# A change to a kernel

A Trainium2 kernel in Tile for eight cores. Each change is traced through the code before it is run; then its result is given, and at the end why.

## The inputs

From the reference program:

~~~python
D_MODEL = 2048
BATCH = 1
SEQ = 512
DEPTH = 1
HEAD_DIM = 128
MIX_WIDTH = D_MODEL
N_RET_HEADS = MIX_WIDTH // HEAD_DIM // 2
N_DIFF_HEADS = MIX_WIDTH // HEAD_DIM // 2
RET_DK = HEAD_DIM
RET_DV = HEAD_DIM
RET_WIDTH = N_RET_HEADS * RET_DV
DIFF_DQK = HEAD_DIM // 2
DIFF_DV = HEAD_DIM
DIFF_WIDTH = N_DIFF_HEADS * DIFF_DV
D_FF = 4 * D_MODEL
RET_CHUNK = 128
Q_BLOCK = 128
ROPE_THETA = 500000.0
RET_THETA = 10000.0
DIFF_ROT_DIM = DIFF_DQK // 4
NORM_EPS = 1e-6
GN_EPS = 1e-5
IN_SPLITS = (RET_WIDTH, RET_WIDTH, RET_WIDTH, RET_WIDTH,
             N_DIFF_HEADS * 2 * DIFF_DQK, N_DIFF_HEADS * 2 * DIFF_DQK, DIFF_WIDTH)
IN_WIDTH = sum(IN_SPLITS)
kernel_name = "hybrid_retention_diffattn_block"
_drawn_inputs = setup_float32
def setup_float32(seed: int = 0) -> dict:
    key = jax.random.key(0)
    ks = jax.random.split(key, 18)
    f32 = jnp.float32
    x = jax.random.normal(ks[0], (BATCH, SEQ, D_MODEL), f32)
    c = jax.random.normal(ks[1], (BATCH, D_MODEL), f32)
    w_ada = jax.random.normal(ks[2], (DEPTH, D_MODEL, 6 * D_MODEL), f32) * (0.5 * D_MODEL ** -0.5)
    b_ada = jax.random.normal(ks[3], (DEPTH, 6 * D_MODEL), f32) * 0.02
    norm1_w = 1.0 + 0.05 * jax.random.normal(ks[4], (DEPTH, D_MODEL), f32)
    norm2_w = 1.0 + 0.05 * jax.random.normal(ks[5], (DEPTH, D_MODEL), f32)
    w_in = jax.random.normal(ks[6], (DEPTH, D_MODEL, IN_WIDTH), f32) * D_MODEL ** -0.5
    ret_gn_w = 1.0 + 0.05 * jax.random.normal(ks[7], (DEPTH, RET_WIDTH), f32)
    diff_lq1 = 0.1 * jax.random.normal(ks[8], (DEPTH, DIFF_DQK), f32)
    diff_lk1 = 0.1 * jax.random.normal(ks[9], (DEPTH, DIFF_DQK), f32)
    diff_lq2 = 0.1 * jax.random.normal(ks[10], (DEPTH, DIFF_DQK), f32)
    diff_lk2 = 0.1 * jax.random.normal(ks[11], (DEPTH, DIFF_DQK), f32)
    diff_subln_w = 1.0 + 0.05 * jax.random.normal(ks[12], (DEPTH, DIFF_WIDTH), f32)
    w_out = jax.random.normal(ks[13], (DEPTH, MIX_WIDTH, D_MODEL), f32) * MIX_WIDTH ** -0.5
    w_mlp1 = jax.random.normal(ks[14], (DEPTH, D_MODEL, D_FF), f32) * D_MODEL ** -0.5
    w_mlp2 = jax.random.normal(ks[15], (DEPTH, D_FF, D_MODEL), f32) * D_FF ** -0.5
    final_norm_w = 1.0 + 0.05 * jax.random.normal(ks[16], (D_MODEL,), f32)
    return {"x": x, "c": c, "w_ada": w_ada, "b_ada": b_ada, "norm1_w": norm1_w,
            "norm2_w": norm2_w, "w_in": w_in, "ret_gn_w": ret_gn_w,
            "diff_lq1": diff_lq1, "diff_lk1": diff_lk1, "diff_lq2": diff_lq2,
            "diff_lk2": diff_lk2, "diff_subln_w": diff_subln_w, "w_out": w_out,
            "w_mlp1": w_mlp1, "w_mlp2": w_mlp2, "final_norm_w": final_norm_w}
def setup_float32(seed=0):
    import zlib
    import numpy as np
    out = dict(_drawn_inputs(seed))
    spreads = {}
    factors = {'norm1_w': 3.733,
     'ret_gn_w': 8.0,
     'diff_lq1': 5.977,
     'diff_lk1': 64.0,
     'diff_lq2': 64.0,
     'diff_subln_w': 32.2,
     'norm2_w': 8.0,
     'diff_lk2': 8.0}
    for name, (base, spread) in spreads.items():
        noise = np.random.default_rng([zlib.crc32(name.encode()), seed]).standard_normal(out[name].shape)
        drawn = base * np.exp(spread * noise) if base else spread * noise
        out[name] = __import__('jax').numpy.asarray(drawn.astype(out[name].dtype))
    for name, factor in factors.items():
        out[name] = (out[name] * factor).astype(out[name].dtype)
    return out
def setup_inputs():
    return {k: jnp.asarray(v).astype(jnp.bfloat16) for k, v in setup_float32(0).items()}
~~~

## The kernel

This version passes the check below. Parts that the changes do not touch are left out, as marked.

~~~python
import math
import ml_dtypes
import numpy as np
import concourse.bass as bass
from concourse import mybir
BF = mybir.dt.bfloat16
F32 = mybir.dt.float32
ALU = mybir.AluOpType
ACTF = mybir.ActivationFunctionType
AX = mybir.AxisListType
CORES = [list(range(8))]
ALL = ("core_a", "core_b", "hbm")
D = 2048
T = 512
KT = 16
# ... lines 16 to 24 left out
def _tables():
    p = np.arange(128)
    ident = np.eye(128, dtype=np.float64)
# ... lines 28 to 36 left out
    mask = np.where(p[None, :] > p[:, None], -1e30, 0.0)
# ... lines 38 to 49 left out
    tab = np.concatenate(
        [perm_d, mask, cos_d, sin_d, sel, perm_r, np.cos(ang_r), np.sin(ang_r)], axis=1
# ... lines 52 to 58 left out
    return b(ident), b(tab), jsum, b(dec.reshape(8 * 128, T))
def kernel(tc, ins, outs):
# ... lines 61 to 66 left out
    pid = nc.sync.partition_id()
    x, out = ins["x"], outs[0]
    V, A, P, S = nc.vector, nc.scalar, nc.gpsimd, nc.sync
    E = mybir.EngineType
    with contextlib.ExitStack() as st:
        cp = st.enter_context(tc.sbuf_pool(name="const", bufs=1))
        wp = st.enter_context(tc.sbuf_pool(name="wts", bufs=1))
# ... lines 74 to 80 stand in the diff
        ada2_r = cp.tile([128, 8, 48], F32, name="ada2_r")
        ada3_r = cp.tile([128, 8, 16], F32, name="ada3_r")
        rs_r = [cp.tile([128, D], BF, name=f"rs_r{t}") for t in range(4)]
        xr = [cp.tile([128, 8, 512], BF, name=f"xr{g}") for g in range(2)]
        og = [
            xr[t // 2][:].rearrange("p r f -> p (r f)")[:, (t % 2) * 2048 : (t % 2) * 2048 + 2048].rearrange(
                "p (r f) -> p r f", r=8
            )
            for t in range(4)
# ... lines 90 to 96 stand in the diff
        )
        sems = list(cc.sems)
        nhalf = cp.tile([128, 4], F32, name="nhalf")
        V.memset(nhalf[:], -0.5)
        def rsqrt(dst, src, mul, eps):
            V.tensor_scalar(dst, src, mul, eps, ALU.mult, ALU.add)
            P.tensor_tensor(dst, dst, nhalf[:, 0 : dst.shape[1]], ALU.pow)
        def exchange(dst, src, **pat):
            s = sems.pop(0)
            inc = cc.remote_dma_broadcast_einops(dst, src, remote_sem=s, **pat)
            cc.wait_inc(s, inc, acquire=[dst])
        last = {}
        def mm(*a, **k):
            last["pe"] = nc.tensor.matmul(*a, **k)
            return last["pe"]
        def after(load, on):
            tc.add_manual_dep(
                load.ins,
                on.ins.name,
                mybir.DependencyInfo(mybir.DependencyClass.Sync, mybir.DependencyReason.DATA),
                reason="pace",
            )
        def weave(chain, filler):
            for need in chain:
                while need > 0:
                    got = next(filler, None)
                    if got is None:
                        break
                    need -= got
        def drain(filler):
            for _ in filler:
                pass
        cT = cp.tile([128, 2], BF, name="cT")
        const = cp.tile([128, 256], BF, name="const")
        ident = const[:, 0:128]
        v1 = cp.tile([96, 128], BF, name="v1")
        v2 = cp.tile([34, 128], BF, name="v2")
        xo = cp.tile([128, 4, 256], BF, name="xo")
        def w8(name, *shape):
            return wp.tile([128, *shape], BF, name=name, tag="w8", bufs=9)
        wada = {}
        def load_ada(i, c, eng=S):
            if c == 0:
                wada[i] = w8(f"wada{i}", 2, D)
            return eng.dma_start(
                out=wada[i][:, :, c * 1024 : (c + 1) * 1024],
                in_=ins["w_ada"][0, :, i * D + c * 1024 : i * D + (c + 1) * 1024].rearrange("(k p) n -> p k n", p=128),
            )
        A.dma_start(out=cT[:], in_=ins["c"][0, :].rearrange("(k p) -> p k", p=128))
        A.dma_start(out=const[:], in_=const_d[:, :])
        load_ada(0, 0, A)
        for t in range(4):
            S.dma_start(
                out=xo[:, t, :],
                in_=x[0, bass.ds(pid * 16 + t * 128, 16), :].rearrange("q (a c) -> a q c", a=8),
# ... lines 152 to 155 left out
        S.dma_start(out=v2[0:16, :], in_=ins["norm1_w"][0, :].rearrange("(k p) -> k p", p=128))
        S.dma_start(out=v1[:], in_=ins["b_ada"][0, :].rearrange("(k p) -> k p", p=128))
        S.dma_start(out=v2[16:32, :], in_=ins["norm2_w"][0, :].rearrange("(k p) -> k p", p=128))
        S.dma_start(out=v2[32:33, :], in_=ins["ret_gn_w"][0:1, :])
        S.dma_start(out=v2[33:34, :], in_=ins["diff_subln_w"][0:1, :])
        cth = cp.tile([128, 2], F32, name="cth")
        A.activation(cth[:], cT[:], ACTF.Tanh, scale=0.5)
        cs2 = cp.tile([128, 2], F32, name="cs2")
        V.scalar_tensor_tensor(cs2[:], cth[:], 1.0, cT[:], ALU.add, ALU.mult)
        cs = cp.tile([128, 2], BF, name="cs")
        V.tensor_scalar(cs[:], cs2[:], 0.5, None, ALU.mult)
# ... lines 167 to 169 left out
        for t in range(4):
            junk = small("junk", 256, BF, 4)
            if t % 2 == 0:
                A.activation(junk[:], xo[:, t, :], ACTF.Square, accum_out=ssq[:, t : t + 1])
            else:
                V.scalar_tensor_tensor(
                    junk[:], xo[:, t, :], 1.0, xo[:, t, :], ALU.mult, ALU.mult, accum_out=ssq[:, t : t + 1]
                )
        pj0 = bank("pj0", "X")
# ... lines 179 to 223 stand in the diff
                        mm(
                            pa[:, ci * 16 + t : ci * 16 + t + 1],
                            wada[i][:, k, t * 128 : (t + 1) * 128],
                            cs[:, k : k + 1],
                            start=(k == 0),
                            stop=(k == 1),
                        )
# ... lines 231 to 234 left out
            last[f"part{name}"] = V.tensor_copy(part[:], pa[:, 0:n])
            last[f"partt{name}"] = part
        def ada_exchange(name, recv):
            exchange(recv[:], last[f"partt{name}"][:], repeat="R p f -> S p R f")
        def ada_mod(name, recv, base):
            n = recv.shape[2]
            mod = cp.tile([128, n], F32, name=f"mod{name}")
            V.tensor_reduce(mod[:], recv[:].rearrange("p r t -> p t r"), AX.X, ALU.add)
            V.tensor_tensor(mod[:], mod[:], badat[:, base : base + n], ALU.add)
            return mod
        drain(ada_mm([0, 1], "1"))
        pv1 = bank("pv1", "X", BF)
        nc.tensor.transpose(pv1[:, 0:96], v1[:], ident[0:96, 0:96])
        nc.tensor.transpose(pv1[:, 128:162], v2[:], ident[0:34, 0:34])
# ... lines 249 to 260 stand in the diff
        perm_d, mask = tabd[:, 0:128], tabd[:, 128:256]
        perm_r = tabr[:, 0:128]
        sel = [tabd[:, 1280 + 32 * i : 1280 + 32 * (i + 1)] for i in range(2)]
        cos_t = {"d": tabd[:, 256:768], "r": tabr[:, 128:640]}
        sin_t = {"d": tabd[:, 768:1280], "r": tabr[:, 640:1152]}
# ... lines 266 to 276 stand in the diff
        fw = cp.tile([128, 256], BF, name="fw")
        S.dma_start(
            out=fw[:],
            in_=ins["final_norm_w"][:].rearrange("(a c) -> a c", a=8).unsqueeze(1).broadcast_to([8, 16, 256]),
        )
        qkT = wp.tile([128, 2, 2, T], BF, name="qkT")
        vtm = wp.tile([128, 4, 2, 128], BF, name="vtm")
# ... lines 284 to 292 stand in the diff
                    sh1[:, kt : kt + 1],
# ... lines 294 to 327 stand in the diff
            A.copy(q[:].rearrange("p a n -> p (a n)"), pqb[kind, g][:])
            qa = sp.tile([128, 2, 256], BF, name="qa", tag="b1k", bufs=10)
# ... lines 330 to 353 stand in the diff
            lp = cp.tile([128, 2, 64], F32, name="lp")
            V.tensor_tensor(lp[:, 0, :], lqk[:, 0, :], lqk[:, 1, :], ALU.mult)
            V.tensor_tensor(lp[:, 1, :], lqk[:, 2, :], lqk[:, 3, :], ALU.mult)
            ls = cp.tile([128, 2], F32, name="ls")
            V.tensor_reduce(ls[:], lp[:], AX.X, ALU.add)
            le = cp.tile([128, 2], F32, name="le")
            A.activation(le[:], ls[:], ACTF.Exp)
            nlam = cp.tile([128, 1], F32, name="nlam")
            V.scalar_tensor_tensor(nlam[:], le[:, 1:2], -0.2, le[:, 0:1], ALU.add, ALU.subtract)
            V.scalar_tensor_tensor(lam_l[:, 0:1], nlam[:], -1.0, nlam[:], ALU.mult, ALU.max)
            V.tensor_scalar(lam_l[:, 0:1], lam_l[:, 0:1], 1.0, None, ALU.max)
            V.reciprocal(lam_l[:, 1:2], lam_l[:, 0:1])
            V.tensor_tensor(lam_l[:, 2:3], nlam[:], lam_l[:, 1:2], ALU.mult)
            V.tensor_tensor(lam_l[:, 3:4], lam_l[:, 1:2], lam_l[:, 1:2], ALU.mult)
            V.tensor_scalar(lam_l[:, 3:4], lam_l[:, 3:4], 1e-5, 1e-35, ALU.mult, ALU.max)
            V.tensor_scalar(lam_l[:, 4:5], lam_l[:, 0:1], 1e-19, 1e17, ALU.mult, ALU.min)
            V.tensor_tensor(lam_l[:, 4:5], lam_l[:, 4:5], lam_l[:, 4:5], ALU.mult)
            V.tensor_scalar(gnw[:, 0:1], vec[:, 32:33], 0.5, None, ALU.mult)
            V.tensor_scalar(gnw[:, 1:2], vec[:, 33:34], 0.8, None, ALU.mult)
        yTs = {}
        def get_yT(g):
            if g not in yTs:
                yTs[g] = sp.tile([128, 2, 2, 128], BF, name="yT", tag="yT", bufs=2)
# ... lines 377 to 415 stand in the diff
                V.tensor_scalar(pex[it, 1][:, 0:n], pex[it, 1][:, 0:n], rc[:, 1:2], None, ALU.mult)
                aa = sp.tile([128, 512], BF, name="aa", tag="b1k", bufs=10)
                V.scalar_tensor_tensor(
# ... lines 419 to 425 stand in the diff
                    nc.tensor.transpose(pt[:, j * 128 : (j + 1) * 128], at[it][:, j * 128 : (j + 1) * 128], ident)
# ... lines 427 to 433 stand in the diff
                for j in range(it + 1):
                    mm(
                        pd[:, tl * 128 : tl * 128 + 128],
                        atT[it][:, j * 128 : (j + 1) * 128],
                        vtm[:, j, 1, :],
                        start=(j == 0 and tl == 0),
                        stop=(j == it),
                        skip_group_check=True,
                    )
            yds = small("yds", 256, F32, 1)
            A.copy(yds[:], pd[:, 0:256])
            for tl in range(2):
                jk = small("jk", 128)
                y_ = yds[:, tl * 128 : tl * 128 + 128]
                V.scalar_tensor_tensor(jk[:], y_, 1.0, y_, ALU.mult, ALU.mult, accum_out=sq[:, tl : tl + 1])
            ok = small("ok", 2)
            V.tensor_scalar(ok[:], sq[:], lam_l[:, 4:5], 3.4028235, ALU.mult, ALU.is_le)
            rsqrt(sq[:], sq[:], 1.0 / 128, lam_l[:, 3:4])
            V.tensor_tensor(sq[:], sq[:], ok[:], ALU.mult)
            yd = small("yd", 256, BF)
# ... lines 454 to 460 stand in the diff
            A.activation(
                get_yT(g)[:, 1, :, :].rearrange("p t n -> p (t n)"), pz[:, 0:256], ACTF.Copy, scale=gnw[:, 1:2]
            )
            yield 0
        def retention(g):
            tiles = (2 * g, 2 * g + 1)
            stl = []
            for j in range(2 * g + 2):
                i0 = max(j * 128, g * 256)
                n = (g + 1) * 256 - i0
                pst = bank("pst", "X")
                mm(
                    pst[:, 0:n],
                    qkT[:, 0, 1, j * 128 : (j + 1) * 128],
                    qkT[:, 0, 0, i0 : i0 + n],
# ... lines 476 to 485 stand in the diff
                    i0, s_ = stl[j]
                    mm(
                        py[:, tl * 128 : tl * 128 + 128],
                        s_[:, it * 128 - i0 : it * 128 - i0 + 128],
                        vtm[:, j, 0, :],
                        start=(j == 0 and tl == 0),
                        stop=(j == it),
                        skip_group_check=True,
                    )
            mv = small("mv", 4)
            for tl, it in enumerate(tiles):
                bs = small("bs", 6)
                V.bn_stats(bs[:], py[:, tl * 128 : tl * 128 + 128])
                V.bn_aggr(mv[:, 2 * tl : 2 * tl + 2], bs[:])
            rr = small("rr", 2)
            mv2 = mv[:].rearrange("p (t v) -> p t v", v=2)
            rsqrt(rr[:], mv2[:, :, 1], 1.0, 1e-5)
            nm = small("nm", 2)
            V.scalar_tensor_tensor(nm[:], mv2[:, :, 0], -1.0, rr[:], ALU.mult, ALU.mult)
            yn = small("yn", 256, BF)
            for tl, it in enumerate(tiles):
                y_ = yn[:, tl * 128 : tl * 128 + 128]
                A.activation(
# ... lines 509 to 528 stand in the diff
                        V.tensor_copy(sb[:, j * 512 : (j + 1) * 512], po[:])
                    else:
                        last["osb"] = A.copy(sb[:, j * 512 : (j + 1) * 512], po[:])
                    if j < 3:
                        yield 530
                exchange(rs_r[2 * g + tl][:], sb[:], rearrange="R (S q) c -> S (R q) c")
                yield 530
        rows = {}
        def bcast_rows(mod, base, name):
            rb = cp.tile([128, 2, 128], BF, name=f"rb{name}")
            for c in range(2):
                V.tensor_copy(
                    rb[:, c, :].rearrange("p (a q) -> p a q", q=16),
                    mod[:, base : base + 16].rearrange("p (a c) -> p c a", c=2)[:, c].unsqueeze(2).broadcast_to([128, 8, 16]),
                )
            return rb
        def row_mm(rbs):
            pg = bank("pg", "Z")
            for i, rb in enumerate(rbs):
                for c in range(2):
                    for j in range(4):
                        mm(
                            pg[32 * j : 32 * j + 32, i * 256 + c * 128 : i * 256 + c * 128 + 128],
                            rb[:, c, 32 * j : 32 * j + 32],
                            ident,
# ... lines 554 to 558 left out
            A.copy(r[:], pg[:, 0 : 256 * len(rbs)])
            return r
        def gather_sum(ts):
            ps = bank("gsum", "Z")
            for i, t in enumerate(ts):
                for h in range(2):
                    for j in range(4):
                        mm(
                            ps[32 * j : 32 * j + 32, i * 256 : i * 256 + 256],
                            sel[h],
                            rs_r[t][:, j * 512 + h * 256 : j * 512 + h * 256 + 256],
# ... lines 570 to 572 left out
                            skip_group_check=True,
                        )
            return ps
        x1 = cp.tile([128, 4, 256], F32, name="x1")
        def mid(g):
            t2 = slice(2 * g, 2 * g + 2)
            ps = gather_sum((2 * g, 2 * g + 1))
            g1row = rows["r"][:, 0:256].unsqueeze(1).broadcast_to([128, 2, 256])
            V.tensor_tensor(x1[:, t2, :], ps[:].rearrange("p (t c) -> p t c", t=2), g1row, ALU.mult)
            V.tensor_tensor(x1[:, t2, :], x1[:, t2, :], xo[:, t2, :], ALU.add)
            sq = small("sqm", 2)
            for i in range(2):
                junk = small("junk", 256, BF, 4)
                if i == 0:
                    A.activation(junk[:], x1[:, 2 * g, :], ACTF.Square, accum_out=sq[:, 0:1])
                else:
                    x_ = x1[:, 2 * g + 1, :]
                    V.scalar_tensor_tensor(junk[:], x_, 1.0, x_, ALU.mult, ALU.mult, accum_out=sq[:, 1:2])
            yield 2300
            pj = bank("pj", "Z")
            mm(pj[:, 0:2], jsum[:], sq[:], start=True, stop=True)
            rr = small("rrm", 2)
            rsqrt(rr[:], pj[:, 0:2], 1.0 / D, 1e-6)
            xn = sp.tile([128, 512], BF, name="xn", tag="b1k", bufs=10)
# ... lines 597 to 602 left out
            pt = bank("pxn", "Z", BF)
            xs = sp.tile([128, 512], BF, name="xs", tag="b1k", bufs=10)
            for i in range(2):
                for c in range(2):
                    o = i * 256 + c * 128
                    nc.tensor.transpose(pt[:, o : o + 128], xn[:, o : o + 128], ident)
                V.tensor_tensor(
                    kt_view(xs, i),
                    pt[:, i * 256 : i * 256 + 256].rearrange("p (c a q) -> p c a q", c=2, q=16),
                    rows["sh2"].rearrange("p (a c) -> p c a", c=2).unsqueeze(3).broadcast_to([128, 2, 8, 16]),
                    ALU.add,
                )
            exchange(xr[g][:], xs[:], repeat="R p f -> S p R f")
            yield 0
        w1, w2 = [], []
        def load_w1(k):
            if k % 4 == 0:
                w1.append(w8(f"w1_{k}", 4, 1024))
            return S.dma_start(
                out=w1[-1][:, k % 4 : k % 4 + 2, :],
                in_=ins["w_mlp1"][0, k * 128 : (k + 2) * 128, :].rearrange("(k p) n -> p k n", p=128),
            )
        def load_w2(k):
            if k % 2 == 0:
                w2.append(w8(f"w2_{k}", 2, D))
            return S.dma_start(out=w2[-1][:, k % 2, :], in_=ins["w_mlp2"][0, k * 128 : (k + 1) * 128, :])
        uTs = {}
        def mlp1(g):
            uT = uTs[g] = wp.tile([128, 8, 256], BF, name="uT", tag="h", bufs=2)
            for i in range(4):
                pu = bank("pu", "Y")
                for f in range(2):
                    ft = 2 * i + f
                    for kt in range(KT):
                        mm(
                            pu[:, f * 256 : f * 256 + 256],
                            w1[kt // 4][:, kt % 4, ft * 128 : (ft + 1) * 128],
                            xr[g][:, :, kt * 32 : kt * 32 + 32],
                            start=(f == 0 and kt == 0),
                            stop=(kt == KT - 1),
                            skip_group_check=True,
                        )
                        if kt % 4 == 3 and (f, kt) != (1, KT - 1):
                            yield 530
                rl = sp.tile([128, 512], F32, name="rl", tag="f2k", bufs=2)
                A.activation(rl[:], pu[:], ACTF.Relu)
                for f in range(2):
                    perm = lambda ap: ap.rearrange("p (R t q) -> p R t q", t=2, q=16)
                    V.tensor_tensor(
                        uT[:, 2 * i + f, :].rearrange("p (t R q) -> p R t q", t=2, q=16),
                        perm(rl[:, f * 256 : f * 256 + 256]),
                        perm(pu[:, f * 256 : f * 256 + 256]),
                        ALU.mult,
                    )
                yield 530
        G2 = cp.tile([128, D], BF, name="G2")
        def g2_rows(mod):
            g2b = wp.tile([128, 16, 128], BF, name="g2b")
            V.tensor_copy(g2b[:], mod[:].unsqueeze(2).broadcast_to([128, 16, 128]))
            yield 2200
            for j in range(4):
                pg2 = bank("pg2", "Y")
                for c4 in range(4):
                    mm(pg2[:, c4 * 128 : (c4 + 1) * 128], g2b[:, 4 * j + c4, :], ident, start=True, stop=True)
                A.copy(G2[:, j * 512 : (j + 1) * 512], pg2[:])
                yield 1000
        def mlp2(t):
# ... lines 670 to 692 stand in the diff
            z = small("z", 256)
            V.tensor_tensor(z[:], ps[:, 0:256], x1[:, t, :], ALU.add)
            junk = small("junk", 256, BF, 4)
            sq = small("sqf", 1)
            A.activation(junk[:], z[:], ACTF.Square, accum_out=sq[:])
            yield 1500
            pj = bank("pj", "Z")
            mm(pj[:, 0:1], jsum[:], sq[:], start=True, stop=True)
            rr = small("rrf", 1)
            rsqrt(rr[:], pj[:, 0:1], 1.0 / D, 1e-6)
            o = small("o", 256, BF)
            V.scalar_tensor_tensor(o[:], z[:], rr[:], fw[:], ALU.mult, ALU.mult)
            exchange(og[t], o[:], repeat="R p f -> S p R f")
            for a in range(8):
                S.dma_start(
                    out=out[0, t * 128 : (t + 1) * 128, 256 * a : 256 * a + 256].rearrange("(R q) c -> q R c", q=16),
# ... lines 709 to 711 left out
        now, ev = 0, {}
        chains, stream, units = [], [], []
        state = {"load": 0, "exch": -10000}
        def seq(*gens):
            for g_ in gens:
                yield from g_
        def spawn(chain, delay=0):
            chains.append([now + delay, chain])
        def step_loads():
            if units and now - state["load"] >= 1650 and now - state["exch"] >= 1200:
                d = units.pop(0)()
                after(d, last["pe"])
                state["load"] = now
        def run():
            nonlocal now
            while chains or stream:
                ready = [c for c in chains if c[0] <= now]
                if ready:
                    c = min(ready, key=lambda c: c[0])
                    need = next(c[1], None)
                    now += 250
                    if need is None:
                        chains.remove(c)
                    else:
                        c[0] = now + need
                    step_loads()
                    continue
                for f in stream:
                    if f[0] is None or ev.get(f[0], 1e12) <= now:
                        got = next(f[1], None)
                        if got is None:
                            stream.remove(f)
                        else:
                            now += got
                        step_loads()
                        break
                else:
                    ts = [c[0] for c in chains] + [t for t in ev.values() if t > now]
                    assert ts, (stream, ev)
                    now = min(ts)
        def flag(name, delay=0):
            ev[name] = now + delay
            return
            yield
# ... lines 756 to 759 left out
        def mark_exchange():
            state["exch"] = now
            return
            yield
        def rows2():
            mod2 = ada_mod("2", ada2_r, 32)
            rows["sh2"] = mod2[:, 16:32]
            a2 = cp.tile([128, 16], F32, name="a2")
            V.scalar_tensor_tensor(a2[:], mod2[:, 32:48], 1.0, vec[:, 16:32], ALU.add, ALU.mult)
            rbs = [bcast_rows(mod2, 0, "g1"), bcast_rows(a2, 0, "a2")]
            yield 1300
            rows["r"] = row_mm(rbs)
# ... lines 772 to 779 stand in the diff
            load_ada(i, 1)
        units += [lambda k=k: load_w1(k) for k in range(0, KT, 2)]
        late = [lambda c=c: load_ada(5, c) for c in range(2)] + [lambda k=k: load_w2(k) for k in range(8)]
        def interleave(ga, gb, lag):
            for kt in range(KT):
                yield next(ga)
                if kt >= lag:
                    yield next(gb)
# ... lines 788 to 819 stand in the diff
                flag("rs1", 3000),
                call(lambda: spawn(seq(wait_for("rs1"), wait_for("ag0"), mid(1), mark_exchange(), flag("ag1", 4000), call(units.extend, late)))),
            )],
            ["ag0", seq(mlp1(0), flag("u0"))],
            ["u0", seq(
                ada_mm([5], "3"),
                call(ada_exchange, "3", ada3_r),
                call(lambda: spawn(seq(g2_chain(), flag("g2")), 3000)),
            )],
            ["ag1", seq(mlp1(1), flag("u1"))],
        ]
        for t in range(4):
            stream.append(["g2", seq(mlp2(t), call(lambda t=t: spawn(final(t), 4500)))])
        def g2_chain():
            yield from g2_rows(ada_mod("3", ada3_r, 80))
        run()
~~~

## The check

Each version is built for the chip and then run in the instruction-level simulator with its race detector on. The run must end, and the outputs must be finite and agree with the reference within bounds. A version can fail by a data race, a semaphore race, a deadlock, NaN or inf, wrong values, a read of memory that it has not written, or a refusal by the build. The simulator fills memory that was never written with NaN and refuses most reads of bytes that still belong to an earlier tile. Tile gives a tile its slot at its first write; tiles of one tag take their slots in the order in which the code first writes them, while other ready work may be reordered; a deadlock over slots is found when the kernel is built.

## Change 1, to the kernel above

~~~diff
--- before.py
+++ after.py
@@ -74,7 +74,7 @@
         sp = st.enter_context(tc.sbuf_pool(name="work", bufs=2))
         pp = st.enter_context(tc.psum_pool(name="ps", bufs=4))
         def bank(name, tag, dt=F32):
-            return pp.tile([128, 512 if dt == F32 else 1024], dt, name=name, tag=tag, bufs=2 if tag == "Z" else 3)
+            return pp.tile([128, 512 if dt == F32 else 1024], dt, name=name, tag=tag, bufs=4 if tag == "X" else 2)
         def small(name, n, dt=F32, bufs=2):
             return sp.tile([128, n], dt, name=name, tag=name, bufs=bufs)
         ada1_r = cp.tile([128, 8, 32], F32, name="ada1_r")
@@ -90,7 +90,7 @@
         ]
         shared = [ada1_r, ada2_r, ada3_r, *rs_r, *xr]
         cc = st.enter_context(
-            tc.collective(replica_groups=CORES, shared_outs=[t[:] for t in shared], sems=19)
+            tc.collective(replica_groups=CORES, shared_outs=[t[:] for t in shared], sems=20)
         )
         st.enter_context(
             tc.manual_schedule(engines={E.PE, E.DVE, E.Activation, E.Pool, E.SP})
@@ -179,45 +179,45 @@
         mm(pj0[:, 0:4], jsum[:], ssq[:], start=True, stop=True)
         rs0 = cp.tile([128, 4], F32, name="rs0")
         rsqrt(rs0[:], pj0[:, 0:4], 1.0 / D, 1e-6)
-        xn0 = cp.tile([128, 4, 256], BF, name="xn0")
+        xn0 = [sp.tile([128, 512], BF, name="xn0", tag="b1k", bufs=10) for _ in range(2)]
         for t in range(4):
-            V.tensor_scalar(xn0[:, t, :], xo[:, t, :], rs0[:, t : t + 1], None, ALU.mult)
+            V.tensor_scalar(xn0[t // 2][:, t % 2 * 256 : t % 2 * 256 + 256], xo[:, t, :], rs0[:, t : t + 1], None, ALU.mult)
         px = bank("px", "X", BF)
         for t in range(4):
             for c in range(2):
                 nc.tensor.transpose(
-                    px[:, t * 256 + c * 128 : t * 256 + c * 128 + 128], xn0[:, t, c * 128 : c * 128 + 128], ident
+                    px[:, t * 256 + c * 128 : t * 256 + c * 128 + 128], xn0[t // 2][:, t % 2 * 256 + c * 128 : t % 2 * 256 + c * 128 + 128], ident
                 )
         def kt_view(xs, t):
             return xs[:].rearrange("p (a c t q) -> p t c a q", c=2, t=2, q=16)[:, t]
-        xs0 = [cp.tile([128, 512], BF, name=f"xs0{g}") for g in range(2)]
-        for t in range(4):
+        xs0 = [sp.tile([128, 512], BF, name="xs0", tag="b1k", bufs=10) for _ in range(2)]
+        def xs_evac(t, eng):
             src = px[:, t * 256 : t * 256 + 256].rearrange("p (c a q) -> p c a q", c=2, q=16)
-            if t % 2 == 0:
-                V.tensor_copy(kt_view(xs0[t // 2], t % 2), src)
-            else:
-                last[f"xs{t // 2}"] = A.copy(kt_view(xs0[t // 2], t % 2), src)
+            return eng(kt_view(xs0[t // 2], t % 2), src)
+        xs_evac(0, V.tensor_copy)
+        last["xs0"] = xs_evac(1, A.copy)
         exchange(xr[0][:], xs0[0][:], repeat="R p f -> S p R f")
         win = {"d": [], "r": []}
         def load_win(kind, k0, n, on=None):
             lo, hi = (4, 7) if kind == "d" else (0, 4)
-            for k in range(k0, k0 + n):
-                if k % 8 == 0:
-                    win[kind].append(w8(f"win{kind}{k}", 8, hi - lo, 128))
+            if k0 % 8 == 0:
+                win[kind].append(w8(f"win{kind}{k0}", 8, hi - lo, 128))
+            yield
+            for g_ in range(lo, hi):
                 d = S.dma_start(
-                    out=win[kind][-1][:, k % 8],
-                    in_=ins["w_in"][0, k * 128 : (k + 1) * 128, :].rearrange("p (g n) -> p g n", g=7)[
-                        :, lo:hi, bass.ds(pid * 128, 128)
-                    ],
+                    out=win[kind][k0 // 8][:, k0 % 8 : k0 % 8 + n, g_ - lo, :],
+                    in_=ins["w_in"][0, k0 * 128 : (k0 + n) * 128, bass.ds(pid * 128 + g_ * 1024, 128)].rearrange(
+                        "(k p) n -> p k n", p=128
+                    ),
                 )
                 if on is not None:
                     after(d, on)
                     on = None
-        load_win("d", 0, 2, last["xs0"])
+                yield
         badat = cp.tile([128, 96], F32, name="badat")
         vec = cp.tile([128, 34], F32, name="vec")
         def ada_mm(chunks, name):
-            pa = bank(f"pa{name}", "Y")
+            pa = bank(f"pa{name}", "Z")
             for ci, i in enumerate(chunks):
                 for t in range(16):
                     for k in range(2):
@@ -249,12 +249,16 @@
         V.tensor_copy(badat[:], pv1[:, 0:96])
         V.tensor_copy(vec[:], pv1[:, 128:162])
         ada_exchange("1", ada1_r)
-        exchange(xr[1][:], xs0[1][:], repeat="R p f -> S p R f")
         mod1 = ada_mod("1", ada1_r, 0)
         sh1 = mod1[:, 0:16]
         a1 = cp.tile([128, 16], F32, name="a1")
         V.scalar_tensor_tensor(a1[:], mod1[:, 16:32], 1.0, vec[:, 0:16], ALU.add, ALU.mult)
-        load_win("d", 2, 14, last["part1"])
+        def pull(gen, n=100):
+            for _ in range(n):
+                if next(gen, gen) is gen:
+                    break
+        for k in range(0, KT, 4):
+            pull(load_win("d", k, 4, last["part1"] if k == 0 else None))
         tabd = cp.tile([128, 1344], BF, name="tabd")
         tabr = cp.tile([128, 1152], BF, name="tabr")
         S.dma_start(out=tabd[:], in_=tab_d[:, 0:1344])
@@ -266,11 +270,14 @@
         lqk = cp.tile([128, 4, 64], BF, name="lqk")
         for i, n in enumerate(("diff_lq1", "diff_lk1", "diff_lq2", "diff_lk2")):
             S.dma_start(out=lqk[:, i, :], in_=ins[n][0:1, :].broadcast_to([128, 64]))
-        load_win("r", 0, 14)
+        lr = [load_win("r", k, 8) for k in (0, 8)]
+        for l in lr:
+            pull(l, 3)
         S.dma_start(out=tabr[:], in_=tab_d[:, 1344:2496])
         dec = cp.tile([128, T], BF, name="dec")
         S.dma_start(out=dec[:], in_=dec_d[bass.ds(pid * 128, 128), :])
-        load_win("r", 14, 2)
+        for l in lr:
+            pull(l)
         wout = wp.tile([128, 2, D], BF, name="wout")
         for h in range(2):
             S.dma_start(out=wout[:, h, :], in_=ins["w_out"][0, bass.ds(pid * 128 + h * 1024, 128), :])
@@ -284,9 +291,9 @@
         sg = wp.tile([128, 4, 128], BF, name="sg")
         pqb, pvb = {}, {}
         hT = [wp.tile([128, KT, 256], BF, name=f"hT{g}", tag="h", bufs=2) for g in range(2)]
-        def modulate(g):
-            for kt in range(KT):
-                V.tensor_scalar(
+        def modulate(g, k0, k1):
+            for kt in range(k0, k1):
+                last["mod"] = V.tensor_scalar(
                     hT[g][:, kt, :].rearrange("p (t R q) -> p R t q", t=2, q=16),
                     xr[g][:, :, kt * 32 : kt * 32 + 32].rearrange("p R (t q) -> p R t q", t=2),
                     a1[:, kt : kt + 1],
@@ -294,34 +301,45 @@
                     ALU.mult,
                     ALU.add,
                 )
-        def qkv(kind, g):
+        def qk_mm(kind, g, kt):
+            if kt == 0:
+                pqb[kind, g] = bank("pq", {"d0": "X", "d1": "Y", "r0": "Z", "r1": "Y"}[f"{kind}{g}"])
+            for s in range(2):
+                mm(
+                    pqb[kind, g][:, s * 256 : s * 256 + 256],
+                    win[kind][kt // 8][:, kt % 8, s, :],
+                    hT[g][:, kt, :],
+                    start=(kt == 0 and s == 0),
+                    stop=(kt == KT - 1),
+                    skip_group_check=True,
+                )
+        def v_mm(kind, g, kt):
             nv = 128 if kind == "d" else 256
-            tag = {"d0": "X", "d1": "Y", "r0": "Z", "r1": "Y"}[f"{kind}{g}"]
-            pq = pqb[kind, g] = bank("pq", tag)
-            pv_ = pvb[kind, g] = bank("pvt", tag)
+            if kt == 0:
+                pvb[kind, g] = bank("pvt", {"d0": "X", "d1": "Y", "r0": "Z", "r1": "Y"}[f"{kind}{g}"])
+            for t in range(2):
+                mm(
+                    pvb[kind, g][:, t * nv : t * nv + nv],
+                    hT[g][:, kt, t * 128 : t * 128 + 128],
+                    win[kind][kt // 8][:, kt % 8, 2:, :].rearrange("p g n -> p (g n)"),
+                    start=(kt == 0 and t == 0),
+                    stop=(kt == KT - 1),
+                    skip_group_check=True,
+                )
+        def qkv_d(g):
             for kt in range(KT):
-                rhs = hT[g][:, kt, :]
-                w = win[kind][kt // 8][:, kt % 8]
-                for s in range(2):
-                    mm(
-                        pq[:, s * 256 : s * 256 + 256],
-                        w[:, s, :],
-                        rhs,
-                        start=(kt == 0 and s == 0),
-                        stop=(kt == KT - 1),
-                        skip_group_check=True,
-                    )
-                for t in range(2):
-                    mm(
-                        pv_[:, t * nv : t * nv + nv],
-                        rhs[:, t * 128 : t * 128 + 128],
-                        w[:, 2:, :].rearrange("p g n -> p (g n)"),
-                        start=(kt == 0 and t == 0),
-                        stop=(kt == KT - 1),
-                        skip_group_check=True,
-                    )
-                yield 394 if kind == "d" else 524
-        def evac_qkv(kind, g):
+                qk_mm("d", g, kt)
+                v_mm("d", g, kt)
+                yield 394
+        def qk_r(g):
+            for kt in range(KT):
+                qk_mm("r", g, kt)
+                yield 262
+        def v_r(g):
+            for kt in range(KT):
+                v_mm("r", g, kt)
+                yield 262
+        def evac_qk(kind, g):
             h = "rd".index(kind)
             gs = slice(g * 256, (g + 1) * 256)
             q = sp.tile([128, 2, 256], BF, name="qs", tag="b1k", bufs=10)
@@ -330,24 +348,23 @@
             qb = sp.tile([128, 2, 256], BF, name="qb", tag="b1k", bufs=10)
             V.tensor_tensor(qa[:], q[:], cos_t[kind][:, gs].unsqueeze(1).broadcast_to([128, 2, 256]), ALU.mult)
             V.tensor_tensor(qb[:], q[:], sin_t[kind][:, gs].unsqueeze(1).broadcast_to([128, 2, 256]), ALU.mult)
-            t2 = slice(2 * g, 2 * g + 2)
-            pv_ = pvb[kind, g]
             if kind == "d":
-                A.copy(vtm[:, t2, 1, :], pv_[:, 0:256].rearrange("p (t n) -> p t n", t=2))
-            yield 1100
+                A.copy(vtm[:, 2 * g : 2 * g + 2, 1, :], pvb["d", g][:, 0:256].rearrange("p (t n) -> p t n", t=2))
+            yield 1900
             pr = bank("pr", "X")
             mm(pr[:], ident, qa[:].rearrange("p a n -> p (a n)"), start=True, stop=False)
             mm(pr[:], perm_r if kind == "r" else perm_d, qb[:].rearrange("p a n -> p (a n)"), start=False, stop=True)
             A.copy(qkT[:, h, 0, gs], pr[:, 0:256])
             V.tensor_copy(qkT[:, h, 1, gs], pr[:, 256:512])
-            if kind == "r":
-                v4 = pv_[:].rearrange("p (t s n) -> p t s n", t=2, s=2)
-                A.copy(vtm[:, t2, 0, :], v4[:, :, 0, :])
-                th = small("th", 256)
-                th3 = th[:].rearrange("p (t n) -> p t n", t=2)
-                A.activation(th3, v4[:, :, 1, :], ACTF.Tanh, scale=0.5)
-                V.scalar_tensor_tensor(sg[:, t2, :], th3, 1.0, v4[:, :, 1, :], ALU.add, ALU.mult)
-            yield 900
+            yield 1200
+        def evac_v(g):
+            t2 = slice(2 * g, 2 * g + 2)
+            v4 = pvb["r", g][:].rearrange("p (t s n) -> p t s n", t=2, s=2)
+            A.copy(vtm[:, t2, 0, :], v4[:, :, 0, :])
+            th = small("th", 256, F32, 1)
+            th3 = th[:].rearrange("p (t n) -> p t n", t=2)
+            A.activation(th3, v4[:, :, 1, :], ACTF.Tanh, scale=0.5)
+            V.scalar_tensor_tensor(sg[:, t2, :], th3, 1.0, v4[:, :, 1, :], ALU.add, ALU.mult)
         lam_l = cp.tile([128, 5], F32, name="lam_l")
         gnw = cp.tile([128, 2], F32, name="gnw")
         def lam_vectors():
@@ -377,39 +394,45 @@
             return yTs[g]
         def diff_attention(g):
             tiles = (2 * g, 2 * g + 1)
-            sums, pex, at, atT = {}, {}, {}, {}
+            sums, mx, pss, pex, at, atT = {}, {}, {}, {}, {}, {}
             for it in tiles:
                 n = (it + 1) * 128
-                sums[it] = small("sums", 2)
-                mx = small("mx", 2)
-                pss = []
+                sums[it], mx[it] = small("sums", 2), small("mx", 2)
+                joint = n <= 256
                 for c in range(2):
-                    ps = bank("pss", "X")
+                    if c == 0 or not joint:
+                        ps = bank("pss", "X")
+                    o = n * c if joint else 0
+                    pss[it, c] = ps[:, o : o + n]
                     cs_ = slice(64 * c, 64 * c + 64)
                     mm(
-                        ps[:, 0:n],
+                        ps[:, o : o + n],
                         qkT[cs_, 1, 0, it * 128 : (it + 1) * 128],
                         qkT[cs_, 1, 1, 0:n],
-                        start=True,
+                        start=(c == 0 or not joint),
                         stop=False,
                         skip_group_check=True,
                     )
-                    mm(ps[:, n - 128 : n], ident, mask, start=False, stop=True, skip_group_check=True)
-                    V.reduce_max(mx[:, c : c + 1], ps[:, 0:n], AX.X)
-                    pss.append(ps)
-                V.tensor_scalar(mx[:], mx[:], -0.125, None, ALU.mult)
+                    mm(ps[:, o + n - 128 : o + n], ident, mask, start=False, stop=True, skip_group_check=True)
+                    if not joint:
+                        V.reduce_max(mx[it][:, c : c + 1], ps[:, 0:n], AX.X)
+                if joint:
+                    V.reduce_max(mx[it][:], ps[:, 0 : 2 * n].rearrange("p (c n) -> p c n", c=2), AX.X)
+                V.tensor_scalar(mx[it][:], mx[it][:], -0.125, None, ALU.mult)
                 for c in range(2):
                     pe = sp.tile([128, 512], BF, name="pe", tag="b1k", bufs=10)
                     A.activation(
                         pe[:, 0:n],
-                        pss[c][:, 0:n],
+                        pss[it, c],
                         ACTF.Exp,
-                        bias=mx[:, c : c + 1],
+                        bias=mx[it][:, c : c + 1],
                         scale=0.125,
                         accum_out=sums[it][:, c : c + 1],
                     )
                     pex[it, c] = pe
-                yield 1000
+                yield 300
+            for it in tiles:
+                n = (it + 1) * 128
                 rc = small("rc", 2)
                 V.reciprocal(rc[:], sums[it][:])
                 V.tensor_tensor(rc[:], rc[:], lam_l[:, 1:3], ALU.mult)
@@ -419,7 +442,7 @@
                     aa[:, 0:n], pex[it, 0][:, 0:n], rc[:, 0:1], pex[it, 1][:, 0:n], ALU.mult, ALU.add
                 )
                 at[it] = aa
-            yield 1500
+            yield 2800 if g == 0 else 4600
             for it in tiles:
                 pt = bank("pt", "X", BF)
                 for j in range(it + 1):
@@ -427,7 +450,7 @@
                 n = (it + 1) * 128
                 atT[it] = sp.tile([128, 512], BF, name="at", tag="b1k", bufs=10)
                 A.copy(atT[it][:, 0:n], pt[:, 0:n])
-                yield 400
+                yield 700
             pd = bank("pd", "X")
             sq = small("sq", 2)
             for tl, it in enumerate(tiles):
@@ -454,7 +477,7 @@
             for tl in range(2):
                 src = yds[:, tl * 128 : tl * 128 + 128]
                 V.tensor_scalar(yd[:, tl * 128 : tl * 128 + 128], src, sq[:, tl : tl + 1], None, ALU.mult)
-            yield 3000
+            yield 3600
             pz = bank("pz", "X", BF)
             for tl in range(2):
                 nc.tensor.transpose(pz[:, tl * 128 : tl * 128 + 128], yd[:, tl * 128 : tl * 128 + 128], ident)
@@ -476,10 +499,13 @@
                     start=True,
                     stop=True,
                 )
-                s_ = sp.tile([128, 256], BF, name="st", tag="st", bufs=4)
+                s_ = sp.tile([128, 256], BF, name="st", tag="st", bufs=6)
                 V.tensor_tensor(s_[:, 0:n], pst[:, 0:n], dec[:, i0 - j * 128 : i0 - j * 128 + n], ALU.mult)
                 stl.append((i0, s_))
-            yield 1000
+            yield 1300 if g == 0 else 2200
+            yield from wait_for(f"vg{g}")
+            evac_v(g)
+            yield 500
             py = bank("py", "X")
             for tl, it in enumerate(tiles):
                 for j in range(it + 1):
@@ -509,20 +535,20 @@
                     y_, py[:, tl * 128 : tl * 128 + 128], ACTF.Identity, bias=nm[:, tl : tl + 1], scale=rr[:, tl : tl + 1]
                 )
             V.tensor_tensor(yn[:], yn[:], sg[:, 2 * g : 2 * g + 2, :].rearrange("p t n -> p (t n)"), ALU.mult)
-            yield 3300
+            yield 4100
             pz = bank("pz", "X", BF)
             for tl in range(2):
                 nc.tensor.transpose(pz[:, tl * 128 : tl * 128 + 128], yn[:, tl * 128 : tl * 128 + 128], ident)
             A.activation(
                 get_yT(g)[:, 0, :, :].rearrange("p t n -> p (t n)"), pz[:, 0:256], ACTF.Copy, scale=gnw[:, 0:1]
             )
-            yield 500
+            yield 600
         def outproj(g):
             yT = yTs[g]
             for tl in range(2):
                 sb = sp.tile([128, D], BF, name="osb", tag="osb", bufs=2)
                 for j in range(4):
-                    po = bank("po", "Y")
+                    po = bank("po", "XY"[g])
                     for h in (1, 0):
                         mm(po[:], yT[:, h, tl, :], wout[:, h, j * 512 : (j + 1) * 512], start=(h == 1), stop=(h == 0))
                     if j == 1:
@@ -670,23 +696,31 @@
             uT = uTs[t // 2]
             tl = t % 2
             sb = sp.tile([128, D], BF, name="msb", tag="osb", bufs=2)
+            tail = t == 3
             for j in range(4):
                 po = bank("pm", "Y")
-                for ft in range(8):
-                    mm(
-                        po[:],
-                        uT[:, ft, tl * 128 : tl * 128 + 128],
-                        w2[ft // 2][:, ft % 2, j * 512 : (j + 1) * 512],
-                        start=(ft == 0),
-                        stop=(ft == 7),
-                    )
-                    if ft % 2 == 1 and ft < 7:
-                        yield 530
-                js = slice(j * 512, (j + 1) * 512)
-                V.tensor_tensor(sb[:, js], po[:], G2[:, js], ALU.mult)
+                width = 256 if tail and j == 3 else 512
+                for o in range(0, 512, width):
+                    for ft in range(8):
+                        mm(
+                            po[:, o : o + width],
+                            uT[:, ft, tl * 128 : tl * 128 + 128],
+                            w2[ft // 2][:, ft % 2, j * 512 + o : j * 512 + o + width],
+                            start=(ft == 0 and o == 0),
+                            stop=(ft == 7),
+                            skip_group_check=True,
+                        )
+                        if ft % 2 == 1 and ft < 7:
+                            yield 530
+                    js = slice(j * 512 + o, j * 512 + o + width)
+                    V.tensor_tensor(sb[:, js], po[:, o : o + width], G2[:, js], ALU.mult)
+                if tail and j in (1, 3):
+                    hs = slice((j - 1) * 512, (j + 1) * 512)
+                    exchange(rs_r[t][:, hs], sb[:, hs], rearrange="R (S q) c -> S (R q) c")
                 if j < 3:
                     yield 530
-            exchange(rs_r[t][:], sb[:], rearrange="R (S q) c -> S (R q) c")
+            if not tail:
+                exchange(rs_r[t][:], sb[:], rearrange="R (S q) c -> S (R q) c")
             yield 530
         def final(t):
             ps = gather_sum((t,))
@@ -772,8 +806,12 @@
         def wait_for(name):
             while ev.get(name, 1e12) > now:
                 yield 200
-        modulate(0)
-        modulate(1)
+        modulate(0, 0, 4)
+        for t in (2, 3):
+            after(xs_evac(t, A.copy), last["mod"])
+        exchange(xr[1][:], xs0[1][:], repeat="R p f -> S p R f")
+        modulate(0, 4, KT)
+        modulate(1, 0, KT)
         lam_vectors()
         for i in (2, 3, 4):
             load_ada(i, 0)
@@ -788,32 +826,32 @@
             for _ in ga:
                 pass
         def stream_qkv():
-            da, db = qkv("d", 0), qkv("d", 1)
+            da, db = qkv_d(0), qkv_d(1)
             yield from interleave(da, db, 5)
-            spawn(seq(evac_qkv("d", 0), diff_attention(0), flag("d0")))
+            spawn(seq(evac_qk("d", 0), diff_attention(0), flag("d0")))
             yield from db
-            spawn(seq(evac_qkv("d", 1), wait_for("d0"), diff_attention(1), flag("d1")))
-            ra = qkv("r", 0)
-            for _ in range(7):
-                yield next(ra)
-            rb = qkv("r", 1)
-            for _ in range(7, KT):
-                yield next(ra)
-                yield next(rb)
-            for _ in ra:
-                pass
-            spawn(seq(evac_qkv("r", 0), retention(0), flag("r0"), wait_for("d0"), flag("att0")))
-            yield from rb
-            spawn(seq(evac_qkv("r", 1), wait_for("r0"), retention(1), wait_for("d1"), flag("att1")))
+            spawn(seq(evac_qk("d", 1), wait_for("d0"), diff_attention(1), flag("d1")))
+            yield from qk_r(0)
+            spawn(seq(evac_qk("r", 0), retention(0), flag("r0"), wait_for("d0"), flag("att0")))
+            yield from v_r(0)
+            flag_now("vg0")
+            yield from qk_r(1)
+            spawn(seq(evac_qk("r", 1), wait_for("r0"), retention(1), wait_for("d1"), flag("att1")))
+            yield from v_r(1)
+            flag_now("vg1")
+        def flag_now(name, delay=0):
+            ev[name] = now + delay
+        ev["ada2"] = 34000
+        state["load"] = 36000
         stream += [
-            [None, stream_qkv()],
             ["att0", seq(outproj(0), mark_exchange(), flag("rs0", 3000))],
-            [None, seq(
+            ["ada2", seq(
                 ada_mm([2, 3, 4], "2"),
                 call(ada_exchange, "2", ada2_r),
                 mark_exchange(),
                 call(lambda: spawn(seq(rows2(), wait_for("rs0"), mid(0), mark_exchange(), flag("ag0", 3500)), 2500)),
             )],
+            [None, stream_qkv()],
             ["att1", seq(
                 outproj(1),
                 mark_exchange(),
~~~

### Trace

1. The diff, in order.
- `bank`: PSUM tags X/Y/Z from 3/3/2 to 4/2/2 banks.
- `sems` 19 to 20.
- `xn0`, `xs0` move to tag `b1k` (1 KiB, 10 slots); `xs_evac` splits the evacuation of `px`.
- `load_win` becomes a generator, one DMA per column group; `pull` drives it.
- `ada_mm` uses Z. The xr[1] exchange moves behind `modulate(0, 0, 4)`.
- `qkv` is split into `qkv_d`, `qk_r`, `v_r`; `evac_v` runs inside `retention`, `th` 2 to 1 buffer, `st` 4 to 6.
- `diff_attention`: both score halves share one bank when n <= 256.
- `outproj(0)` uses X. `mlp2(3)` splits its last bank and its exchange.
- The stream order, `ada2` at 34000, flags `vg0`/`vg1`.

2. Banks: 4+2+2 = 8, against 3+3+2 = 8 before. The Trainium skill gives eight 2 KiB banks, so the pool fits exactly.

3. Semaphores. Exchanges: xr0, ada1, xr1, ada2, ada3 = 5; `outproj` 4; `mid` 2; `mlp2` 3+2 = 5; `final` 4. The sum is 20, and `sems.pop(0)` has 20 entries, one per exchange. No semaphore is shared by two exchanges.

4. SBUF: -2 KiB (`xn0`), -2 KiB (`xs0`), -1 KiB (`th`), +1 KiB (`st`, two of 512 B). Usage falls.

5. `px`. The transposes write all 1024 bf16 columns. t=0 is read by DVE, t=1 by ACT, t=2,3 by ACT behind `last["mod"]`. Can ACT wait for itself? `modulate(0, 0, 4)` needs `a1`, which comes from the ada1 exchange and pv1, all traced before. Until then X holds pj0, px, pv1: three of four. `xs0[1]` is first written by t=2 and completed by t=3, before its exchange reads it. `modulate(1, 0, KT)` follows the exchange's acquire of xr[1]. Closed.

6. `load_win`. k0 = 0, 4, 8, 12: tiles are made at 0 and 8, and `win[kind][k0 // 8]` gives 0, 0, 1, 1. Destination `[:, 0:4 or 4:8, g_-4, :]` is [128,4,128]; the source column is `pid*128 + g_*1024`, equal to group g_, offset pid*128 of the old view. For "r", `pull(l, 3)` makes the tile and issues groups 0 and 1; the second pull issues groups 2 and 3. `next(gen, gen) is gen` ends a spent generator. The w8 order is wada0, wada1, wind0, wind8, winr0, winr8, wada2..4: nine slots, nine tiles. All nine are loaded before their matmuls are traced.

7. Matmul groups of qkv. `pqb` and `pvb` are opened at kt==0 with start only on the first half; the second half finds cleared bits and overwrites, as the Trainium skill (PSUM) states for the zero region. The halves use disjoint columns.

8. The tracing loop: can two polling chains starve the streams? A poll costs 250 and asks for 200, so two pollers stay ready in turn. That loops for ever if both wait on stream work. By hand: 27 steps of 394 give 10638, chain d0 spawns; d1 at 12858; r0 near 21300. d1 polls for "d0", which chain d0 alone sets near 26634. r0 starts polling "vg0" near 27384, with d1 already out of its wait. So r0 polls alone, alternating with 262-steps; `v_r(0)` ends and vg0 is set near 32492, then `evac_v(0)` is traced near 33000.

9. Continuing: `ada2` opens at 34000. r0 ends near 39000, setting r0 and att0; `outproj(0)` stands first in the list and needs only eight stretches of 530. `rows2` polls "rs0", which then needs only time. Chain r1 spawns after `qk_r(1)` and spends 1900+1200+2200 before polling "vg1". By then `outproj(0)` has flagged rs0. The yields of `ada_mm` are left out, but an earlier or later end by a few thousand leaves this order. No livelock is found.

10. `evac_v(g)` reads pvb["r", g]. It follows `wait_for(f"vg{g}")`, set only after `v_r(g)` is spent, so the matmuls are traced before. vtm half 0 and sg are read by `py` and `yn` after it. `st`: 2 tiles for g=0 and 4 for g=1, within 6.

11. Slots. Z: r0's pq is released near 21800, pvt near 33000, pa2 comes at 34000; even an early pa2 has pq's bank. Y: d1's two banks go at its first chain step; r1 takes both later. `pu` comes with ag0, near 53000 or later; pq's bank is free then, and `pu` releases its own bank within each i. X: pq/pvt of d0 take two; every other X tile made in `run` is consumed inside the step that makes it. `b1k`: the peak is four `pe`, up to two `aa`, and two of `qa`/`qb`, under 10. No slot cycle appears.

12. Loads into reused w8 slots. Units start near 37650 at 1650 apart. w1_8 takes wind0's slot long after the d matmuls. Eight w1 loads end near 52000, about when `mlp1(0)` can start. The late units come after `mid(1)`, near 71000; `ada_mm([5])` follows 32 steps of 530 plus `outproj(1)`, near 77000. wada5 exists by then, though this margin is only a few thousand.

13. Joint scores. n=128: columns 0:128 and 128:256. n=256: 0:256 and 256:512, within 512. c=0 starts and clears the bank; its mask matmul adds on columns with set bits; c=1 with start=False lands on clear bits and overwrites, then its mask adds. `reduce_max` over [128,2,n] gives two maxima. Values agree.

14. Row tiles: c=0 reads partitions 0:64, c=1 reads 64:128, and both now write one bank. The Trainium skill (PSUM) warns that writes from different row tiles into one bank × quadrant collide, and queue order alone does not separate them. Are they adjacent on the PE? Between them stands `mm(ps[:, o + n - 128 : o + n], ident, mask, ...)` with K=128, which occupies all row groups. Concurrency exists only between matmuls on distinct row groups, so this one overlaps neither neighbour, and c=1 cannot start beside c=0. The next tile's c=0 writes another tile, again after a mask matmul. It closes on that line, with some doubt about how a detector treats the pair.

15. `mlp2(3)`, j=3. o=0 starts and clears the bank; DVE reads 0:256; o=256 writes without start on clear bits. Same-bank accesses by PE and DVE are ordered by the dependency tracker. Exchanges: j=1 sends columns 0:1024, j=3 sends 1024:2048; DVE writes only 1024: after the first. `final(3)` reads rs_r[3] behind both acquires. A remote core reaches `mlp2(3)` only after xr[1] from every core's `mid(1)`, hence after the local gather read rs_r[3].

16. Remote rewrites of xr[1] by `mid(1)` need every core's `outproj(1)`, which needs hT[1] and so the later-placed exchange and modulate. Ordered.

17. Weighing: no certain fault was found. The riskiest new access is the c=1 score matmul sharing a bank with c=0's row tile, closed by the full-height mask matmul between them; the tracing loop's timing is second. The forecast is a pass, with a PSUM bank conflict the likeliest failure.

Verdict before the run: it passes the check (chance of passing: 77 in 100).

### Result

The version failed with a data race.

~~~text
concourse.bass_interp.WorkerRaceCondition: Worker process crashed during simulation: 1 (exit code 1), 2 (exit code 1), 3 (exit code 1), 4 (exit code 1), 5 (exit code 1), 6 (exit code 1), 7 (exit code 1), 8 (exit code 1)
Worker 1 raised bass_rust.PsumBankConflict: PSUM bank conflict (core 0): PE WRITE(pss_549) and the earlier PE WRITE(pss_549) both use PSUM bank 3, partitions 0-31, and nothing orders them: the earlier instruction is PE instruction #435 and engine PE is only synchronized with PE instructions through #413. PSUM collision: two Tensor Engine matmuls from different row tiles (stationary operands at SBUF partitions 0 and 64, tiling mode 64x128) write the same PSUM bank quadrant (partitions 0-127 and 0-127) without ordering. The PE array runs different row tiles of one tiling mode concurrently; on tr [cut]
Prior Instruction I-550 :  PE Matmult wait:S[DVE_88]>=69 out=[dt.float32@pss_549_set:[[512, 128], [1, 128]]] in=[dt.bfloat16@qkT_310_set+1536:[[2048, 64], [1, 128]], dt.bfloat16@qkT_310_set+1024:[[2048, 64], [1, 128]]] start_tensor_calc=True stop_tensor_calc=False tile_size=(64, 128) tile_position=(0, 0) ldweights=False  layer=timed_kernel
Current Instruction I-552 :  PE Matmult out=[dt.float32@pss_549_set+128:[[512, 128], [1, 128]]] in=[dt.bfloat16@qkT_310_set+132608:[[2048, 64], [1, 128]], dt.bfloat16@qkT_310_set+132096:[[2048, 64], [1, 128]]] start_tensor_calc=False stop_tensor_calc=False tile_size=(64, 128) tile_position=(64, 0) ldweights=False  layer=timed_kernel
Prior Instruction Traceback:
File "kernel.py", line 873, in kernel
run()
File "kernel.py", line 765, in run
need = next(c[1], None)
File "kernel.py", line 751, in seq
yield from g_
File "kernel.py", line 408, in diff_attention
~~~

## Trying a fix

Step 14 raised this pair but closed it wrongly. The message (cut after "on tr") names two writes to pss_549: the prior I-550, tile_position=(0, 0), is c=0, and the current I-552, tile_position=(64, 0), offset 128, is c=1 at n=128. The mask matmul between them is in the same queue and adds no wait: PE is synchronized only through #413, while the earlier write is #435. `if c == 0 or not joint:` set it off, putting both row tiles into one bank for it=0 and, likewise, it=1. Tile adds nothing beyond queue order there, so without a wait or an explicit drain between them each row tile needs its own bank. The non-joint arm, already used by g=1, supplies that; the hoisted `mx`, the split loops and the bank counts stay. No other printed place of the change puts two row tiles into one bank.

~~~diff
--- before.py
+++ after.py
@@ -399,24 +399,18 @@
                 n = (it + 1) * 128
                 sums[it], mx[it] = small("sums", 2), small("mx", 2)
-                joint = n <= 256
                 for c in range(2):
-                    if c == 0 or not joint:
-                        ps = bank("pss", "X")
-                    o = n * c if joint else 0
-                    pss[it, c] = ps[:, o : o + n]
+                    ps = bank("pss", "X")
+                    pss[it, c] = ps[:, 0:n]
                     cs_ = slice(64 * c, 64 * c + 64)
                     mm(
-                        ps[:, o : o + n],
+                        ps[:, 0:n],
                         qkT[cs_, 1, 0, it * 128 : (it + 1) * 128],
                         qkT[cs_, 1, 1, 0:n],
-                        start=(c == 0 or not joint),
+                        start=True,
                         stop=False,
                         skip_group_check=True,
                     )
-                    mm(ps[:, o + n - 128 : o + n], ident, mask, start=False, stop=True, skip_group_check=True)
-                    if not joint:
-                        V.reduce_max(mx[it][:, c : c + 1], ps[:, 0:n], AX.X)
-                if joint:
-                    V.reduce_max(mx[it][:], ps[:, 0 : 2 * n].rearrange("p (c n) -> p c n", c=2), AX.X)
+                    mm(ps[:, n - 128 : n], ident, mask, start=False, stop=True, skip_group_check=True)
+                    V.reduce_max(mx[it][:, c : c + 1], ps[:, 0:n], AX.X)
                 V.tensor_scalar(mx[it][:], mx[it][:], -0.125, None, ALU.mult)
                 for c in range(2):
~~~

Each score half now starts its own bank, so no bank receives both row tiles without a release by its readers in between. The cost is two X banks per query tile instead of one for g=0; X has four, and both are read by the Exp in the same chain step, as g=1 already does. SBUF, semaphores and tracing times are unchanged. The remaining risk is a later fault hidden by this early stop, such as the split exchange of `mlp2(3)`. Chance of passing: 82 in 100.

The patched version passed the check.

The run confirms that one bank per score half removes the conflict, and that the rest of the change passes the check; the patched version was not run on a chip. The patch cures the fault and adds no wait between the halves. It gives up the shared score bank and the single `reduce_max` per query tile for g=0. The code shows no other place to mend.

## Why change 1 failed

The deciding rule is in the Trainium skill's PSUM page: two TensorE writes from different row tiles of one tiling mode may not use one bank and quadrant at the same time unless software orders them. Before the change, `bank("pss", "X")` inside the c loop kept them apart. The skill measured such a collision on trn2 as error 1004 at four or more fp32 columns per matmul. Whether the mask matmul would keep this pair apart on a chip was not run.

The trace in hindsight. Step 14 reached the right place and cited the skill's warning, then closed it on the claim that "Concurrency exists only between matmuls on distinct row groups". The page leaves the synchronization between different row tiles to software, and Tile orders two TensorE accesses to one bank by queue order alone, so nothing printed supports the claim as a substitute for a wait. Step 17 repeats the same closure. Under Tile each row tile of one tiling mode that would write the same PSUM bank and quadrant as another gets a PSUM tile of its own, unless a wait or an explicit drain stands between them. The removed lines of the diff showed that arrangement.

Step 11 does not name the `at` tiles, which share the tag `b1k`, but its conclusion stands. They are first written after the four `pe` have been read to make the two `aa`, so they are not live beside the four `pe` and do not raise the peak. The patched version keeps these tiles and passed.

To carry over. When a change puts matmuls of one tiling mode whose stationary operands start at different partitions, such as 0 and 64, into one quadrant of one PSUM bank, look for a real wait or an explicit drain between them, or give each row tile its own bank; PE queue order and a full-height matmul in between do not count as one for the detector.
